# A change to a kernel

A Trainium2 kernel in Tile. Each change is traced through the code before it is run; then its result is given, and at the end why.

## The inputs

From the reference program:

~~~python
D_MODEL = 1024
BATCH = 1
SEQ = 256
DEPTH = 2
N_EVEN = (DEPTH + 1) // 2
N_ODD = DEPTH // 2
EPS = 1e-6
GLA_HEADS = 4
GLA_DK = 64
GLA_DV = 128
GLA_RANK = 16
GLA_TAU = 16.0
GLA_CHUNK = 64
GLA_QK = GLA_HEADS * GLA_DK
GLA_V = GLA_HEADS * GLA_DV
SWA_HEADS = 8
SWA_KV_HEADS = 2
SWA_HEAD_DIM = 64
SWA_GROUP = SWA_HEADS // SWA_KV_HEADS
WINDOW = 128
SWA_BLOCK = 128
SWA_Q = SWA_HEADS * SWA_HEAD_DIM
SWA_KV = SWA_KV_HEADS * SWA_HEAD_DIM
N_BUCKETS = 32
MAX_DISTANCE = 128
IN_SPLITS = (GLA_QK, GLA_QK, GLA_V, GLA_V, GLA_RANK, SWA_Q, SWA_KV, SWA_KV)
IN_COLS = GLA_QK + GLA_QK + GLA_V + GLA_V + GLA_RANK + SWA_Q + SWA_KV + SWA_KV
MIX_OUT = GLA_V + SWA_Q
POOL_WINDOWS = (2, 4, 8, 16)
POOL_GROUP = D_MODEL // 4
D_FF = 4 * D_MODEL
DEPTH_2 = 1
PLE_DIM = 256
MOBA_HEADS = 8
MOBA_HEAD_DIM = D_MODEL // 16
MOBA_WIDTH = MOBA_HEADS * MOBA_HEAD_DIM
MOBA_BLOCK = 256
MOBA_TOPK = 3
MOBA_Q_CHUNK = 64
RET_HEADS = 4
RET_HEAD_DIM = D_MODEL // 8
RET_CHUNK = 256
def setup_inputs(seed=0):
    out = dict(first_inputs(seed))
    for name, value in second_inputs(seed + 1).items():
        if name != "x":
            out[name + "_2"] = value
    return out
def setup_inputs(seed=0):
    import zlib
    import numpy as np
    out = dict(_drawn_inputs(seed))
    spreads = {}
    factors = {'gla_b_gate': 6.075,
     'gla_norm_w': 5.666,
     'attn_sinks': 8.0,
     'attn_norm_2': 3.161,
     'ret_norm_2': 7.448,
     'ffn_norm_2': 11.904,
     'conv_b_2': 31.371,
     'ple_norm_2': 200.0,
     'final_norm_2': 23.822,
     'p_2': 8.0,
     'w_ple_2': 8.0,
     'w_ple_gate_2': 8.0}
    for name, (base, spread) in spreads.items():
        noise = np.random.default_rng([zlib.crc32(name.encode()), seed]).standard_normal(out[name].shape)
        drawn = base * np.exp(spread * noise) if base else spread * noise
        out[name] = __import__('jax').numpy.asarray(drawn.astype(out[name].dtype))
    for name, factor in factors.items():
        out[name] = (out[name] * factor).astype(out[name].dtype)
    return out
~~~

## The kernel

This version passes the check below. Parts that the changes do not touch are left out, as marked.

~~~python
from contextlib import ExitStack
import numpy as np
import concourse.bass as bass
import concourse.tile as tile
from concourse import mybir
from concourse.masks import make_identity
from concourse._compat import with_exitstack
F32 = mybir.dt.float32
F32R = mybir.dt.float32r
BF16 = mybir.dt.bfloat16
I32 = mybir.dt.int32
AF = mybir.ActivationFunctionType
ALU = mybir.AluOpType
AX = mybir.AxisListType
P = 128
S = 256
D = 1024
KC = 8
# ... lines 19 to 28 left out
def bform(w, nper=2 * P):
    k, n = w.shape
    u = n // nper
    return w.reshape(k // P, P, u, nper).transpose(2, 1, 0, 3).reshape(u, P, (k // P) * nper)
# ... lines 33 to 52 left out
def constants():
# ... lines 54 to 66 left out
    sm = np.ones((P, 2 * S), np.float32)
# ... lines 68 to 77 left out
    dec = np.where(t >= 0, np.exp(log_g[None, :, None] * np.maximum(t, 0)), 0.0) * P ** -0.5
    out["decay"] = dec.reshape(P, 4 * 2 * P).astype(np.float32)
# ... lines 80 to 86 left out
def pack(inputs):
# ... lines 88 to 113 left out
    gq, gk, gv, gg, glr, sq, sk, sv = (
        w[:, :256], w[:, 256:512], w[:, 512:1024], w[:, 1024:1536], w[:, 1536:1552], w[:, 1552:2064], w[:, 2064:2192], w[:, 2192:2320],
    )
    sqh = sq.reshape(D, 2, 4, 64).transpose(0, 2, 1, 3).reshape(D, 512)
    out["wa"] = kform(np.concatenate([gv, gg], axis=1), 2)
    out["wb"] = kform(np.concatenate([gq, gk, sk, sv, sqh[:, :128], glr, np.zeros((D, 112), np.float32)], axis=1), 2)
    out["wsq1"] = bform(sqh[:, 128:256], P)[0]
    out["wsq2"] = bform(sqh[:, 256:512])[0]
# ... lines 122 to 125 left out
    out["w1"] = np.stack([bform(a["mlp_w1"][l]) for l in range(2)])
    out["w2"] = np.stack([kform(a["mlp_w2"][l], 2) for l in range(2)])
# ... lines 128 to 130 left out
    out["w_qk"] = np.concatenate([bform(mq), bform(mk), bform(rq), bform(rk)], axis=0)
# ... lines 132 to 134 left out
    out["w_ug"] = bform(ug.reshape(D, 22 * 256))
# ... lines 136 to 143 left out
class Job:
    def __init__(self, load, parts):
        self.load, self.parts = load, list(parts)
# ... lines 147 to 158 left out
class Net:
    E = 4
    R = 4
    def __init__(self, ctx, tc, a, out):
# ... lines 163 to 168 left out
        self.hp = pool("acts", 2)
# ... lines 170 to 173 left out
        self.bgq = []
# ... lines 175 to 178 left out
    def by_hand(self):
        return self.tc.manual_schedule(engines={mybir.EngineType.DVE, mybir.EngineType.Activation})
    def table(self, name="natural_log_exp_and_others"):
        self.tc.keep_in_program_order(self.nc.scalar.preload_act_table_set(name))
# ... lines 183 to 185 left out
    def g(self, shape, name="g", dtype=F32):
        n = int(np.prod(shape[1:]))
        assert n <= (2048 if dtype == BF16 else 1024)
        t = self.gp.tile([shape[0], n], dtype, tag="g", name=self.name(name))
        if len(shape) == 2:
            return t
        if len(shape) == 3:
            return t.rearrange("p (a b) -> p a b", a=shape[1])
        return t.rearrange("p (a b c) -> p a b c", a=shape[1], b=shape[2])
    def sm(self, n, name="s"):
        return self.tp.tile([P, 16], F32, tag="sm", name=self.name(name))[:, :n]
    def bank(self, name="bk"):
        return self.wkp.tile([P, 512], F32, tag="wk", name=self.name(name))
    def accs(self):
        return [self.accp.tile([P, D], F32, tag="acc", name=self.name("acc")) for _ in range(2)]
    def dma(self, out, in_):
        self.nc.sync.dma_start(out, in_)
    def col(self, name, i=None):
        at, n = COL[name]
        return self.colpack[:, at : at + n] if i is None else self.colpack[:, at + i : at + i + 1]
# ... lines 206 to 209 left out
    def bg(self, n=1, ahead=1):
        for _ in range(n):
            if not self.bgq:
                return
            for j in self.bgq[:ahead]:
                j.fetch()
            self.bgq[0].parts.pop(0)()
            if not self.bgq[0].parts:
                self.bgq.pop(0)
    def prefetch(self, ahead):
        for j in self.bgq[:ahead]:
            j.fetch()
    def take(self, job, ahead=1):
        while job in self.bgq:
            self.bg(1, ahead)
        return job.w
# ... lines 226 to 233 left out
    def split(self, hi, lo, src):
        self.nc.scalar.copy(hi, src)
# ... lines 236 to 241 left out
    def unit_halves(self, raws, k):
        tile = lambda s: self.wp.tile([P, HALF], F32R, tag="half", name=self.name(s))
        parts = [(raw, tile("hi"), tile("lo")) for raw in raws]
        upper = lambda r, h, l: lambda: self.nc.scalar.copy(h, r)
# ... lines 246 to 253 left out
    def mm3(self, out, l, r, start, stop):
        mm = self.nc.tensor.matmul
        mm(out, l[0], r[0], start=start, stop=False, skip_group_check=True)
        mm(out, l[1], r[0], start=False, stop=False, skip_group_check=True)
        mm(out, l[0], r[1], start=False, stop=stop, skip_group_check=True)
    def aform(self, out, xT, w, tb, ks, first, last, c0=0):
        n = out.shape[-1]
        ts = slice(tb * P, tb * P + P)
        for i, (kx, kw) in enumerate(ks):
            for c in range(0, n, 512):
                e = min(n, c + 512)
                self.mm3(
                    out[:, c:e],
                    (xT[0][:, kx, ts], xT[1][:, kx, ts]),
# ... lines 268 to 271 left out
    def bform(self, out, xT, w, c, ks, first, last):
        for i, (kx, kw) in enumerate(ks):
            self.mm3(
                out,
                w.chunk(kw, c, c + P),
                (xT[0][:, kx, :], xT[1][:, kx, :]),
                first and i == 0,
                last and i == len(ks) - 1,
            )
    def acts(self, name="hT"):
        return (
            self.hp.tile([P, KC, S], F32R, tag="hh", name=self.name(name)),
            self.hp.tile([P, KC, S], F32R, tag="hl", name=self.name(name)),
        )
    def rsig(self, out, ms, scale, eps):
        t = self.sm(int(np.prod(out.shape[1:])), "ln")
        if len(out.shape) == 3:
            t = t.rearrange("p (a b) -> p a b", a=out.shape[1])
        self.nc.scalar.activation(t, ms, AF.Ln, bias=eps, scale=scale)
        self.nc.scalar.activation(out, t, AF.Exp, scale=-0.5)
    def squares(self, src, vector=False):
        junk = self.g([P, D], "junk")
        t = self.sm(1, "st")
        if vector:
            self.nc.vector.scalar_tensor_tensor(junk, src, 1.0, src, ALU.mult, ALU.mult, accum_out=t)
# ... lines 297 to 299 left out
    def root(self, t):
        r = self.sm(1, "r")
# ... lines 302 to 305 left out
    def diag(self, r):
        t = self.dgp.tile([P, P], F32, tag="dg", name=self.name("dg"))
        self.nc.vector.tensor_scalar_mul(t, self.ident, r)
        return t
    def chain(self, tb, xT, A, B=None, x=None, r=None, how="d"):
# ... lines 311 to 316 left out
        else:
            xn = self.g([P, D], "xn")
            for h in range(2):
# ... lines 320 to 322 left out
                else:
                    nc.scalar.activation(xn[:, hs], x[:, hs], AF.Copy, scale=r)
        def turn(together=False, shared=False):
            splits = []
            for h in range(2):
                b = self.bank("tr").rearrange("p (a b) -> p a b", a=4)
                for i in range(4):
# ... lines 330 to 333 left out
                    else:
                        nc.tensor.transpose(b[:, i], xn[:, at], self.ident)
                v = self.g([P, 4, P], "v")
                if B is None:
                    nc.vector.tensor_mul(v, b, A[:, 4 * h : 4 * h + 4, None].to_broadcast([P, 4, P]))
                else:
                    for i in range(4):
                        kc = 4 * h + i
                        a_, b_ = A[:, kc : kc + 1], B[:, kc : kc + 1]
                        if h and shared:
                            nc.vector.tensor_scalar(v[:, i], b[:, i], a_, b_, op0=ALU.mult, op1=ALU.add)
                        else:
                            nc.scalar.activation(v[:, i], b[:, i], AF.Identity, scale=a_, bias=b_)
                dst = (slice(None), slice(4 * h, 4 * h + 4), slice(tb * P, tb * P + P))
                splits.append(lambda dst=dst, v=v: self.split(xT[0][dst], xT[1][dst], v))
# ... lines 349 to 353 left out
    def update(self, tb, acc, G=None):
# ... lines 355 to 364 left out
    def gated(self, tb, acc, G):
# ... lines 366 to 369 left out
        def add(h):
            x = self.x[tb][:, h * 512 : h * 512 + 512]
            nc.vector.tensor_add(x, x, ts[h])
        return mul, add
    def ada(self, l, j, gscale=None):
# ... lines 375 to 379 left out
        def ss(kc, t, w):
            nc.vector.scalar_tensor_tensor(w, w, 1.0, self.crow, ALU.mult, ALU.mult, accum_out=o.raw[:, t, kc : kc + 1])
        def ab(k0, k1):
            s = slice(k0, k1)
            t = self.sm(k1 - k0, "t")
            nc.vector.tensor_add(t, o.raw[:, 1, s], self.col(f"bsc{l}{j}")[:, s])
            nc.vector.scalar_tensor_tensor(o.A[:, s], t, 1.0, self.col(f"nw{l}{j}")[:, s], ALU.add, ALU.mult)
            nc.vector.tensor_add(o.B[:, s], o.raw[:, 0, s], self.col(f"bsh{l}{j}")[:, s])
# ... lines 388 to 396 left out
        def row_job(key, i, src, bias):
            def load():
                if i == 0:
                    o.acc[key] = self.ap.tile([P, D], F32, tag="acc", name=self.name("racc"))
                    nc.gpsimd.memset(o.acc[key], 0.0)
                    nc.gpsimd.dma_start(o.acc[key][0:1, :], bias)
                job.w = self.fetch(src[i])
            def part(t):
                w = job.w[t]
                kc = 2 * i + t
                nc.vector.scalar_tensor_tensor(o.acc[key], w, self.ccol[:, kc : kc + 1], o.acc[key], ALU.mult, ALU.add)
            job = Job(load, [lambda: part(0), lambda: part(1)])
            return job
        def fin(key, done):
            parts = [self.g([P, D], "gs", F32R) for _ in range(2)]
            self.split(*parts, o.acc[key])
            for h in range(2):
                hs = slice(h * 512, h * 512 + 512)
                b = self.bank("gb")
# ... lines 416 to 418 left out
        def gate_done(hs, b):
# ... lines 420 to 423 left out
            if gscale is None:
                nc.scalar.copy(o.G[:, hs], b)
            else:
                nc.vector.tensor_mul(o.G[:, hs], b, o.gs[:, hs])
        def shift_done(hs, b):
            if hs.start == 0:
                o.Brow = self.g([P, D], "Brow")
            nc.scalar.copy(o.Brow[:, hs], b)
        def scale_done(hs, b):
            if hs.start == 0:
                o.Arow = self.row(self.r_nw10, D, "Arow")
            nc.vector.scalar_tensor_tensor(o.Arow[:, hs], b, 1.0, o.Arow[:, hs], ALU.add, ALU.mult)
        o.acc = {}
        o.ss, o.ab = ss, ab
        rows = lambda key, src, bias: [row_job(key, i, src, bias) for i in range(4)]
# ... lines 439 to 442 left out
        o.g_fin = lambda: fin("g", gate_done)
# ... lines 444 to 446 left out
    def finals(self, accs, xT, units, mid, end, first=True):
        ws = [u() for u, _ in units]
        while self.bgq:
            self.bg()
        for tb in range(2):
            for i, (w, (_, ks)) in enumerate(zip(ws, units)):
                xt = xT(i) if callable(xT) else xT
                self.aform(accs[tb], xt, w, tb, ks, first and i == 0, i == len(units) - 1)
            (end if tb else mid)()
    def tok_split(self, src, xT, kc0, tb, scale=None):
        b = self.bank("mt")
        for i in range(4):
            self.nc.tensor.transpose(b[:, i * P : i * P + P], src[:, i * P : i * P + P], self.ident)
        dst = (slice(None), slice(kc0, kc0 + 4), slice(tb * P, tb * P + P))
        b = b.rearrange("p (a b) -> p a b", a=4)
        if scale is None:
            self.split(xT[0][dst], xT[1][dst], b)
        else:
            hi, lo = xT[0][dst], xT[1][dst]
            self.nc.scalar.activation(hi, b, AF.Identity, scale=scale)
            self.nc.vector.scalar_tensor_tensor(lo, b, scale, hi.bitcast(F32), ALU.mult, ALU.subtract)
    def setup(self):
        nc, a = self.nc, self.a
        cp = self.cp
        self.ident = cp.tile([P, P], F32, name="ident")
        make_identity(nc, self.ident)
# ... lines 473 to 475 left out
        nc.scalar.copy(self.ones_r, ones)
# ... lines 477 to 485 left out
        for tb in range(2):
            t = cp.tile([P, D], F32, name=f"x{tb}")
            self.dma(t, a["x"][tb * P : tb * P + P])
            self.x.append(t)
        nc.scalar.activation(self.crow, self.crow, AF.Silu)
        self.ccol = cp.tile([P, KC], F32, name="ccol")
        nc.scalar.activation(self.ccol, self.col("c"), AF.Silu)
        self.table()
# ... lines 494 to 498 left out
    def scores(self, tb, q, k, bias, nsink, order, fill=0):
# ... lines 500 to 503 left out
        nm = self.sm(8, "nm")
        den = self.sm(8, "den")
        for p0 in range(0, 8, per):
            hh = order[p0 : p0 + per]
            hs = slice(hh[0], hh[-1] + 1, hh[1] - hh[0])
            b = self.bank("sc").rearrange("p (a b) -> p a b", a=per)
            bias(b, hh, nk, lambda h: (q(h, tb), k(h, nk)))
            m = self.sm(per, "m")
# ... lines 512 to 514 left out
            else:
                nc.vector.scalar_tensor_tensor(nm[:, hs], m, -1.0, nsink[:, hs], ALU.mult, ALU.min)
            self.bg(fill, 3)
            for i, h in enumerate(hh):
                nc.scalar.activation(
                    s[(p0 + i) // 4][:, (p0 + i) % 4, :nk], b[:, i], AF.Exp, bias=nm[:, h : h + 1], accum_out=den[:, h : h + 1]
                )
        if nsink is not None:
            es = self.sm(8, "es")
            nc.vector.tensor_sub(es, nm, nsink)
            nc.scalar.activation(es, es, AF.Exp)
            nc.vector.tensor_add(den, den, es)
        rd = self.sm(8, "rd")
        nc.vector.reciprocal(rd, den)
        return s, rd
    def values(self, tb, state, v, order):
        nc = self.nc
        s, rd = state
        pTs = []
        for hg in range(2):
            pT = self.g([P, tb + 1, 4, P], "pT")
            pTs.append(pT)
            for kb in range(tb + 1):
                b = self.bank("pt").rearrange("p (a b) -> p a b", a=4)
                for i in range(4):
                    nc.tensor.transpose(b[:, i], s[hg][:, i, kb * P : kb * P + P], self.ident)
                nc.scalar.copy(pT[:, kb], b)
        def products():
            o = self.bank("o").rearrange("p (h d) -> p h d", h=8)
            for p in range(8):
                h = order[p]
# ... lines 546 to 548 left out
            nc.vector.tensor_mul(ow.rearrange("p (h d) -> p h d", h=8), o, rd[:, :, None].to_broadcast([P, 8, 64]))
            return ow
        return products
    def hybrid_start(self, ad):
# ... lines 553 to 567 left out
        jobs += self.bgq
        self.bgq = jobs
# ... lines 570 to 575 left out
        xT = self.acts("h0")
# ... lines 577 to 579 left out
        for tb in range(2):
            nc.vector.tensor_scalar_mul(xn[tb], self.x[tb], rs[tb])
        def turn(h):
            for tb in range(2):
                b = self.bank("tr")
                for i in range(4):
                    kc = 4 * h + i
                    nc.tensor.transpose(b[:, i * P : i * P + P], xn[tb][:, kc * P : kc * P + P], self.ident)
                nc.scalar.copy(xnT[h][:, :, tb * P : tb * P + P], b.rearrange("p (a b) -> p a b", a=4))
        def mod(kc):
            job = self.bgq.pop(0)
            assert job is mods[kc]
            for t in range(2):
                ad.ss(kc, t, job.w[t])
            self.prefetch(4)
            ad.ab(kc, kc + 1)
            v = self.g([P, S], "v")
            nc.scalar.activation(
                v, xnT[kc // 4][:, kc % 4], AF.Identity, scale=ad.A[:, kc : kc + 1], bias=ad.B[:, kc : kc + 1]
            )
            nc.scalar.copy(xT[0][:, kc], v)
            return lambda: nc.vector.tensor_sub(xT[1][:, kc], v, xT[0][:, kc].bitcast(F32))
        def weights(job, low):
            assert self.bgq.pop(0) is job
# ... lines 604 to 607 left out
            self.prefetch(4)
            return job.w
        def upper(job):
            job.upper[0]()
            job.upper[1]()
        turn(0)
        accs = self.accs()
        low = mod(0)
        upper(was[0])
        wa = weights(was[0], low)
        turn(1)
        b = self.bank("rb")
        nc.tensor.matmul(b[:8, :384], rb, oh, start=True, stop=True)
        rbd = self.g([8, 384], "rbd")
        nc.scalar.copy(rbd, b[:8, :384])
        scr = self.dp.tile([8, 384], F32, name="scr")
        banks = [self.bank("fm").rearrange("p (a b) -> p a b", a=2) for _ in range(4)]
        for i in range(4):
            if i:
                low = mod(2 * i)
                upper(was[i])
                low2 = mod(2 * i + 1)
                upper(wbs[i])
                low()
                wa = weights(was[i], low2)
            for tb in range(2):
                self.aform(accs[tb], xT, wa, tb, [(2 * i, 0)], i == 0, False)
            low = None
            if i == 0:
                low = mod(1)
                upper(wbs[0])
            wb = weights(wbs[i], low)
            for tb in range(2):
                self.aform(accs[tb], xT, wa, tb, [(2 * i + 1, 1)], False, i == 3)
            if i == 1:
                self.dma(scr, rbd)
                o.sink = self.row(self.r_sink, 8, "sink")
            if i == 2:
                o.wg = self.g([16, S], "wg")
                self.dma(o.wg, a["gla_wg"])
                o.smask = self.g([P, 512], "smask")
                self.dma(o.smask, a["smask"])
                o.cmask = self.cp.tile([P, P], I32, name="cmask")
                self.dma(o.cmask, a["cmask"])
                o.flip = self.cp.tile([P, P], F32, name="flip")
                self.dma(o.flip, a["flip"])
                o.bias = [self.g([P, 4, S], "bias") for _ in range(2)]
# ... lines 655 to 660 stand in the diff
                    o.glr = self.cp.tile([16, S], F32, name="glr")
                    nc.scalar.copy(o.glr, banks[3][:16, 1])
                    o.sq = self.g([P, 4, S], "sq")
                    nc.scalar.activation(o.sq[:, 0], banks[3][:, 0], AF.Copy, scale=0.125)
                if i == 3 and f == 4:
                    for t in range(2):
                        nc.tensor.matmul(banks[3][:, t], o.wg[:, t * P : t * P + P], o.glr, start=True, stop=True)
        nc.vector.tensor_scalar_mul(o.sink, o.sink, -1.0)
        o.xT, o.accs, o.banks = xT, accs, banks
        return o
    def hybrid(self, ad, nxt, mid, end):
        nc, a = self.nc, self.a
        jsq = [self.unit_job(a["wsq1"], KC, 1024), self.unit_job(a["wsq2"], KC)]
        jwo = [self.unit_job(a["w_out"][u], 2) for u in range(4)]
        g, m = ad.g_jobs(), nxt.s_jobs()
        self.bgq = jsq + g[:2] + jwo[:2] + g[2:] + jwo[2:] + m
        with self.tc.manual_schedule(engines={mybir.EngineType.DVE, mybir.EngineType.Activation, mybir.EngineType.SP}):
            o = self.hybrid_start(ad)
        xT, accs0, banks = o.xT, o.accs, o.banks
# ... lines 680 to 749 stand in the diff
                lambda h, tb: sq[half(h), h % 4, tb * P : tb * P + P],
                lambda h, nk: skT[half(h), 0, :nk],
                window,
                sink,
                order,
                fill,
# ... lines 756 to 774 stand in the diff
                hp = slice(hf * 64, hf * 64 + 64)
                b = self.bank("at")[:, :S].rearrange("p (h i) -> p h i", h=2)
# ... lines 777 to 785 stand in the diff
                hp, blk = (h % 2) * 64, h // 2
                nc.tensor.matmul(
                    b[hp : hp + 64, blk], ke[ps, c // 2, blk, hp : hp + 64], gv[ps, c // 2, h * P : h * P + P], start=True, stop=True
                )
            t = self.g([P, 2, P], "st")
            if c == 0:
                nc.vector.tensor_copy(t, b)
# ... lines 793 to 803 stand in the diff
            ss = self.sm(4, "ss").rearrange("p (a b) -> p a b", a=2)
            cs_ = [c for c in (2 * tb, 2 * tb + 1) if c > 0]
            os_ = []
            for hf in range(2):
                hp = slice(hf * 64, hf * 64 + 64)
                o = self.bank("og")[:, :S].rearrange("p (h e) -> p h e", h=2)
                os_.append(o)
                for blk in range(2):
                    h = 2 * blk + hf
                    nc.tensor.matmul(o[:, blk], aT[:, hf, blk], gv[:, tb, h * P : h * P + P], start=True, stop=False, skip_group_check=True)
# ... lines 814 to 820 stand in the diff
            self.bg(fill, 3)
            r = self.sm(4, "r").rearrange("p (a b) -> p a b", a=2)
            self.rsig(r, ss, 1.0 / P, self.eps)
            g4 = gw[:, tb].rearrange("p (a b e) -> p a b e", a=2, b=2)
            for hf in range(2):
                for blk in range(2):
                    nc.vector.scalar_tensor_tensor(
# ... lines 828 to 863 stand in the diff
        end(accs)
    def pooling(self, ad):
        nc, a = self.nc, self.a
        o = Ada()
        pT = self.acts("pl")
        band = [self.g([P, 2, 4, P], "band"), self.g([P, 1, 4, P], "band")]
        src = a["band"].rearrange("p (b g t) -> p b g t", b=3, g=4)
        self.dma(band[0], src[:, :2])
        self.dma(band[1], src[:, 2:])
        ht = []
        def load():
            upper, lower, o.w = self.unit_halves(self.fetch(a["pool_w"]), 8)
            o.acc = self.accs()
            for f in upper:
                f()
            def rest():
                for f in lower:
                    f()
            return rest
        halves = [slice(i * 512, i * 512 + 512) for i in range(2)]
        def scaled(tb):
            h = self.g([P, D], "ht")
            ht.append(h)
            for hs in halves:
                nc.vector.tensor_mul(h[:, hs], self.x[tb][:, hs], ad.Arow[:, hs])
        def norm(tb, r):
            for hs in halves:
                nc.vector.scalar_tensor_tensor(ht[tb][:, hs], ht[tb][:, hs], r, ad.Brow[:, hs], ALU.mult, ALU.add)
        def pool(tb):
            ts = slice(tb * P, tb * P + P)
            bs = [self.bank("pl").rearrange("p (a b) -> p a b", a=4) for _ in range(2)]
            for src in range(tb + 1):
                for kc in range(8):
                    f, g = slice(kc * P, kc * P + P), kc // 2
                    m = band[0][:, tb, g] if src == tb else band[1][:, 0, g]
                    nc.tensor.matmul(
                        bs[kc // 4][:, kc % 4], ht[src][:, f], m, start=src == 0 and kc % 4 == 0, stop=src == tb, skip_group_check=True
                    )
            def split(i):
                ks = slice(4 * i, 4 * i + 4)
                self.split(pT[0][:, ks, ts], pT[1][:, ks, ts], bs[i])
            return split
        def mix(tb):
            for g in range(4):
                self.aform(o.acc[tb][:, g * S : g * S + S], pT, o.w, tb, [(k, k) for k in (2 * g, 2 * g + 1)], True, True)
        o.load, o.scaled, o.norm, o.pool, o.mix = load, scaled, norm, pool, mix
        return o
    def entry(self, srcs, xT):
        nc = self.nc
        allk = [(k, k) for k in range(KC)]
# ... lines 914 to 931 left out
        def run(tb, post=None, between=None):
            n = len(srcs)
            t = self.g([P, n, S], "tok")
            tok.append(t)
            for u, w in enumerate(o.ws):
                if between and tb == 0 and u == n - 1:
                    between()
                b = self.bank("en")
                self.aform(b[:, :S], xT, w, tb, allk, True, True)
                nc.scalar.copy(t[:, u], b[:, :S])
# ... lines 942 to 947 left out
        def fin(u, post):
            b = self.bank("et")
            for f in range(2):
                for tb in range(2):
                    c = f * S + tb * P
                    nc.tensor.transpose(b[:, c : c + P], tok[tb][:, u, f * P : f * P + P], self.ident)
# ... lines 954 to 956 left out
    def mlp(self, l, xT, en, mid, end):
        nc, a = self.nc, self.a
        allk = [(k, k) for k in range(KC)]
        E, R = self.E, self.R
# ... lines 961 to 968 left out
        def up(u):
            w = self.unit(a["w1"][l, u], KC)
            b = self.bank("up")
            for f in range(2):
                self.bform(b[:, f * S : f * S + S], xT, w, f * P, allk, True, True)
            return b
        first = []
        en.run(1, post, lambda: first.append(up(E)))
        accs = None
        down = lambda d: self.unit(a["w2"][l, d], 2)
        ks = [(0, 0), (1, 1)]
        for u in range(E, 16):
# ... lines 981 to 987 left out
            self.bg(3 + d % 2 if l == 0 else 4)
# ... lines 989 to 991 left out
    def mixer2_entry(self, xT):
# ... lines 993 to 998 left out
        def run(tb, between=None):
            for u in range(4):
                if between and u == 3:
                    between()
                self.aform(o.accs[tb], xT, o.ws[u], tb, [(2 * u, 0), (2 * u + 1, 1)], u == 0, u == 3)
            nc.scalar.copy(o.mv[:, tb], o.accs[tb][:, :512])
# ... lines 1005 to 1007 left out
    def mixer2(self, xT, en, mid, end):
        nc, a = self.nc, self.a
        allk = [(k, k) for k in range(KC)]
# ... lines 1011 to 1016 left out
        nc.scalar.copy(dist, t)
        t = self.g([P, 8, P], "slopes")
        self.dma(t, a["slopes"].rearrange("p (h q) -> p h q", h=8))
        nc.scalar.copy(slopes, t)
        def project(dst, i, j, scale=1.0):
            w = self.unit(a["w_qk"][2 * i + j], KC)
            b = self.bank("qk").rearrange("p (a b) -> p a b", a=2)
            for f in range(2):
                self.bform(b[:, f], xT, w, f * P, allk, True, True)
            nc.scalar.activation(dst[:, 2 * j : 2 * j + 2], b, AF.Copy, scale=scale)
# ... lines 1027 to 1031 left out
        mT = self.acts("m2")
        half = lambda h: slice((h % 2) * 64, (h % 2) * 64 + 64)
        def alibi(b, hh, nk, qk):
            for i, h in enumerate(hh):
                nc.tensor.matmul(b[:, i], *qk(h), start=True, stop=False, skip_group_check=True)
                nc.tensor.matmul(b[:, i], slopes[:, h], dist[:, S - nk :], start=False, stop=True, skip_group_check=True)
        order = [0, 2, 4, 6, 1, 3, 5, 7]
        def m_scores(tb):
            return self.scores(
# ... lines 1041 to 1045 left out
                order,
            )
        def m_values(tb, st):
            ow = self.values(tb, st, lambda h, kb: mv[:, kb, h * 64 : h * 64 + 64], order)()
            self.tok_split(ow, mT, 0, tb)
        rq, rk = self.g([P, 4, S], "rq"), self.g([P, 4, S], "rk")
        dec = self.g([P, 4, S], "dec")
        self.dma(dec, a["decay"].rearrange("p (h t) -> p h t", h=4))
        s0 = m_scores(0)
        project(rq, 2, 0)
        m_values(0, s0)
        s1 = m_scores(1)
        project(rq, 2, 1)
        project(rk, 3, 0)
        m_values(1, s1)
# ... lines 1061 to 1063 left out
        for hg in range(2):
            b = self.bank("rs").rearrange("p (a b) -> p a b", a=2)
# ... lines 1066 to 1068 left out
            nc.vector.tensor_mul(p0[:, 2 * hg : 2 * hg + 2], b, dec[:, 2 * hg : 2 * hg + 2])
        p1 = self.g([P, 4, P], "p1")
        b = self.bank("rs").rearrange("p (a b) -> p a b", a=4)
        for h in range(4):
            nc.tensor.matmul(b[:, h], rk[:, h, P:], rq[:, h, P:], start=True, stop=True)
        nc.vector.tensor_mul(p1, b, dec[:, :, :P])
        ws = [self.unit(a["w_rg"][u], 4) for u in range(2)]
        gw = self.g([P, 2, 512], "rgw")
        def gate(tb):
            b = self.bank("rg")
            for u in range(2):
                self.aform(b, xT, ws[u], tb, [(4 * u + k, k) for k in range(4)], u == 0, u == 1)
            nc.scalar.activation(gw[:, tb], b, AF.Silu)
            nc.vector.tensor_mul(gw[:, tb], gw[:, tb], rn)
        def retention(tb):
            o = self.bank("ro").rearrange("p (h e) -> p h e", h=4)
# ... lines 1085 to 1090 left out
            for h in range(4):
                st = self.sm(6, "bn")
                nc.vector.bn_stats(st, o[:, h])
                nc.vector.bn_aggr(mvr[:, h], st)
            r = self.sm(4, "r")
            self.rsig(r, mvr[:, :, 1], 1.0, self.gn_eps)
            orr = self.g([P, 512], "orr")
            for h in range(4):
                nc.vector.tensor_scalar(
                    orr[:, h * P : h * P + P], o[:, h], mvr[:, h, 0:1], r[:, h : h + 1], op0=ALU.subtract, op1=ALU.mult
                )
            nc.vector.tensor_mul(orr, orr, gw[:, tb])
# ... lines 1103 to 1105 left out
        self.table()
        rets = [retention(0), retention(1)]
        accs = self.accs()
        for tb in range(2):
            self.tok_split(rets[tb], mT, 4, tb)
        units = [(lambda u=u: self.unit(a["w_out_2"][u], 2), [(2 * u, 0), (2 * u + 1, 1)]) for u in range(4)]
        self.finals(accs, mT, units, lambda: mid(accs), lambda: end(accs))
    def ffn(self, xT, en, mid, end):
        nc, a = self.nc, self.a
        allk = [(k, k) for k in range(KC)]
        sT = [None] * 11
        def post(j, b):
            up, gt = b[:, :S], b[:, S:]
            u = self.g([P, S], "u")
            nc.scalar.activation(u, up, AF.Identity, bias=self.col("cb", j), scale=self.col("cw2", j))
            nc.vector.scalar_tensor_tensor(u[:, 1:], up[:, : S - 1], self.col("cw1", j), u[:, 1:], ALU.mult, ALU.add)
            nc.vector.scalar_tensor_tensor(u[:, 2:], up[:, : S - 2], self.col("cw0", j), u[:, 2:], ALU.mult, ALU.add)
# ... lines 1123 to 1129 left out
        def up(j):
            w = self.unit(a["w_ug"][j], KC)
            b = self.bank("up")
            for f in range(2):
                self.bform(b[:, f * S : f * S + S], xT, w, f * P, allk, True, True)
            return b
        E, R = 4, 4
        first = []
        self.table("gelu_apprx_tanh_and_others")
        en.run(1, post, lambda: first.append(up(E)))
        accs = None
# ... lines 1141 to 1152 left out
        self.table()
# ... lines 1154 to 1156 left out
    def per_layer(self):
# ... lines 1158 to 1165 left out
        def half(tb):
            for h in range(2):
                hs = slice(h * 512, h * 512 + 512)
                b = self.bank("ple")
                self.aform(b, pT, w, tb, [(0, 0), (1, 1)], True, True, hs.start)
                nc.scalar.copy(out[tb][:, hs], b)
        return out, half
    def run(self):
        nc, a = self.nc, self.a
        self.setup()
        ad = {(l, j): self.ada(l, j, self.r_pool if (l, j) == (1, 0) else None) for l in range(2) for j in range(2)}
        E = self.E
        def link(chain, en, fill=0):
            turn = chain(1)
            en.load()
            def between():
                turn()
                self.bg(fill, 2)
            en.run(0, between=between)
        h1 = self.acts("h1")
        e1 = self.entry([a["w1"][0, u] for u in range(E)], h1)
        def c1(tb, accs):
            self.update(tb, accs[tb], ad[0, 0].G)
            return self.chain(tb, h1, ad[0, 1].A, ad[0, 1].B, how="m")
        d = ad[1, 0]
        def end1(accs):
            fin = lambda f: Job(None, [f])
            self.bgq = (
                ad[0, 1].g_jobs()
                + d.p_jobs()
                + [fin(ad[0, 1].g_fin)]
# ... lines 1197 to 1200 left out
                + ad[1, 1].s_jobs()
                + [fin(d.g_fin)]
            )
            link(lambda tb: c1(tb, accs), e1, 6)
        self.hybrid(ad[0, 0], ad[0, 1], lambda accs: c1(0, accs)(), end1)
        box = {}
        def mid(accs):
            pl = box["pl"] = self.pooling(d)
            with self.by_hand():
                self.update(0, accs[0], ad[0, 1].G)
                sq = self.squares(self.x[0])
                pl.scaled(0)
                r = self.root(sq)
# ... lines 1214 to 1216 left out
        def end(accs):
            pl = box["pl"]
            h3 = box["h3"] = self.acts("h3")
            e3 = box["e3"] = self.entry([a["w1"][1, u] for u in range(E)], h3)
            e3.fetch()
            G, A, B = d.G, ad[1, 1].A, ad[1, 1].B
            with self.by_hand():
                e3.upper(0)
                mul, add = self.gated(1, accs[1], ad[0, 1].G)
# ... lines 1226 to 1231 left out
                add(0)
                add(1)
                sq = self.squares(self.x[1])
                pl.scaled(1)
                r = self.root(sq)
                e3.upper(1)
                mul, add = self.gated(0, pl.acc[0], G)
# ... lines 1239 to 1241 left out
                add(0)
                split = pl.pool(1)
                split(0)
                add(1)
                split(1)
                pl.mix(1)
                sq = self.squares(self.x[0])
                e3.lower(0, 0)
                turn = self.chain(0, h3, A, B, self.x[0], self.root(sq), "d")
                e3.lower(0, 1)
                e3.upper(2)
                e3.lower(1, 0)
                turn(True, True)
                e3.lower(1, 1)
                mul, add = self.gated(1, pl.acc[1], G)
                mul(0)
                mul(1)
                e3.lower(2)
                e3.upper(3)
                add(0)
                add(1)
                sq = self.squares(self.x[1])
                e3.lower(3)
                turn = self.chain(1, h3, A, B, self.x[1], self.root(sq), "d")
            e3.run(0, between=turn)
        self.mlp(0, h1, e1, mid, end)
        self.bgq = ad[1, 1].g_jobs() + [Job(None, [lambda: None, ad[1, 1].g_fin])]
        def c4(tb, accs):
            self.update(tb, accs[tb], ad[1, 1].G)
# ... lines 1271 to 1277 left out
            rr = self.sm(1, "rr")
            nc.vector.scalar_tensor_tensor(rr, q, r, r, ALU.mult, ALU.mult)
            r2 = self.sm(1, "r2")
            self.rsig(r2, rr, 1.0 / D, self.eps)
            nc.vector.tensor_mul(r2, r2, r)
            turn = self.chain(tb, box["h4"], self.col("attn"), None, y, r2, how="s")
            nc.vector.tensor_scalar_mul(x, y, r)
            return turn
        def mid4(accs):
            box["h4"] = self.acts("h4")
# ... lines 1288 to 1290 left out
        self.mlp(1, box["h3"], box["e3"], mid4, lambda accs: link(lambda tb: c4(tb, accs), box["e4"]))
        def c5(tb, accs):
            self.update(tb, accs[tb])
            return self.chain(tb, box["h5"], self.col("ffn"), how="m")
        def mid5(accs):
            box["h5"] = self.acts("h5")
# ... lines 1297 to 1304 left out
        def c6(tb, accs):
            self.update(tb, accs[tb])
            return self.chain(tb, box["h6"], self.col("ple"), how="s")
        def mid6(accs):
            box["h6"] = self.acts("h6")
            box["fin2"] = self.row(self.r_fin2, D, "fin2")
            c6(0, accs)()
        def end6(accs):
            ws = [self.unit(a["w_pg"][u], 2) for u in range(4)]
            class Gate:
                def __init__(g, tb, at, n):
                    g.tb, g.n, g.hs = tb, n, slice(at, at + n)
                    g.b = self.bank("pg")[:, :n]
# ... lines 1318 to 1322 left out
                def add(g):
# ... lines 1324 to 1331 left out
            def out(tb, o, ss):
                t, r = self.sm(1, "t"), self.sm(1, "r")
                nc.vector.tensor_reduce(t, ss, axis=AX.X, op=ALU.add)
                self.rsig(r, t, 1.0 / D, self.eps)
                for h in range(2):
# ... lines 1337 to 1339 left out
                    else:
                        nc.scalar.activation(o[:, hs], o[:, hs], AF.Copy, scale=r)
# ... lines 1342 to 1344 left out
            with self.by_hand():
                os_ = [self.g([P, D], "o") for _ in range(2)]
                ss = [self.sm(2, "ss"), self.sm(3, "ss")]
                self.table("sigmoid_and_others")
                g0[0].sigmoid()
                g0[0].add()
# ... lines 1351 to 1354 left out
                g0[1].add()
                g0[1].sums(ss[0][:, 1:2])
                g0[1].scaled(os_[0])
                self.table()
                out(0, os_[0], ss[0])
                self.table("sigmoid_and_others")
# ... lines 1361 to 1363 left out
                g1[0].add()
# ... lines 1365 to 1367 left out
                g1[1].add()
                g1[2].sigmoid()
                self.table()
                sums(1)
                g1[2].add()
# ... lines 1373 to 1393 left out
~~~

## The check

Each version is built for the chip and then run in the instruction-level simulator with its race detector on. The run must end, and the outputs must be finite and agree with the reference within bounds. A version can fail by a data race, a semaphore race, a deadlock, NaN or inf, wrong values, a read of memory that it has not written, or a refusal by the build. The simulator fills memory that was never written with NaN and refuses most reads of bytes that still belong to an earlier tile. Tile gives a tile its slot at its first write; tiles of one tag take their slots in the order in which the code first writes them, while other ready work may be reordered; a deadlock over slots is found when the kernel is built.

## Change 1, to the kernel above

~~~diff
--- before.py
+++ after.py
@@ -655,6 +655,12 @@
                 for t in range(2):
                     by_query = bass.AP(tensor=scr.tensor, offset=scr.offset + 4 * t * 384, ap=[[1, P], [384, 4], [1, S]])
                     self.dma(o.bias[t], by_query)
+            if i == 3:
+                o.gw = self.g([P, 2, 512], "gw")
+                self.table("silu_and_others")
+                for tb in range(2):
+                    nc.scalar.activation(o.gw[:, tb], accs[tb][:, 512:], AF.Silu)
+                self.table()
             for f in (7, 6, 5, 4, 3, 2, 1, 0):
                 self.bform(banks[f // 2][:, f % 2], xT, wb, f * P, [(2 * i, 0), (2 * i + 1, 1)], i == 0 and f % 2 == 1, i == 3)
                 if i == 3 and f == 6:
@@ -680,70 +686,31 @@
         wg, smask, cmask, sink, flip, bias = o.wg, o.smask, o.cmask, o.sink, o.flip, o.bias
         allk = [(k, k) for k in range(KC)]
         sq, lg = o.sq, banks[3]
-        w1 = self.take(jsq[0], 3)
+        gw = o.gw
+        gv = self.g([P, 2, 512], "gv")
         skT = self.g([P, 2, S], "skv")
-        nc.scalar.copy(skT, banks[2])
         az = self.g([P, 2, S], "az")
         la = self.g([P, 2, S], "la")
-        gv = self.g([P, 2, 512], "gv")
-        gw = self.g([P, 2, 512], "gw")
-        for tb in range(2):
-            nc.vector.tensor_copy(gv[:, tb], accs0[tb][:, :512])
-        w2 = self.take(jsq[1], 3)
-        for b in range(2):
-            nc.scalar.activation(az[:, b], lg[:, b], AF.Abs, bias=self.col("bg", b))
-            nc.vector.tensor_scalar(la[:, b], lg[:, b], self.col("bg", b), 0.0, op0=ALU.add, op1=ALU.min)
-        nc.scalar.activation(az, az, AF.Exp, scale=-1.0)
-        nc.scalar.activation(az, az, AF.Ln, bias=1.0)
-        self.bg(2, 3)
-        nc.vector.tensor_sub(la, la, az)
+        cs = self.g([P, 2 * S], "cs")
+        k_sb = self.g([P, 2, S], "gk")
+        q_sb = self.g([P, 2, S], "gq")
+        e1, e2, e3f = (self.g([P, 2 * S], f"e{i}") for i in (1, 2, 3))
         flat = lambda t: t.rearrange("p a b -> p (a b)")
-        cs = self.g([P, 2 * S], "cs")
-        nc.vector.tensor_tensor_scan(cs, smask, flat(la), 0.0, ALU.mult, ALU.add)
-        k_sb = self.g([P, 2, S], "gk")
-        nc.scalar.copy(k_sb, banks[1])
-        q_sb = self.g([P, 2, S], "gq")
-        nc.scalar.activation(q_sb, banks[0], AF.Copy, scale=0.125)
-        b = self.bank("sq")
-        self.bform(b[:, :S], xT, w1, 0, allk, True, True)
-        b2 = self.bank("sq").rearrange("p (a b) -> p a b", a=2)
-        for f in range(2):
-            self.bform(b2[:, f], xT, w2, f * P, allk, True, True)
-        cs8 = cs.rearrange("p (c t) -> p c t", c=8)
-        e3 = self.g([P, 8, 64], "e3")
-        nc.vector.tensor_sub(e3, cs8[:, :, 63:64].to_broadcast([P, 8, 64]), cs8)
-        e1 = self.g([P, 2 * S], "e1")
-        e2 = self.g([P, 2 * S], "e2")
-        nc.scalar.activation(e2, cs, AF.Exp, scale=-1.0 / 16)
-        nc.scalar.activation(e1, cs, AF.Exp, scale=1.0 / 16)
-        nc.scalar.activation(e3, e3, AF.Exp, scale=1.0 / 16)
-        dec = self.sm(8, "dec")
-        nc.scalar.activation(dec, cs8[:, :, 63], AF.Exp, scale=1.0 / 16)
-        nc.scalar.activation(sq[:, 1], b[:, :S], AF.Copy, scale=0.125)
-        self.bg(1, 3)
-        nc.vector.tensor_mul(e2, e2, flat(k_sb))
-        nc.vector.tensor_mul(e1, e1, flat(q_sb))
-        e3f = e3.rearrange("p c t -> p (c t)")
-        nc.vector.tensor_mul(e3f, e3f, flat(k_sb))
-        self.table("silu_and_others")
-        for tb in range(2):
-            nc.scalar.activation(gw[:, tb], accs0[tb][:, 512:], AF.Silu)
-        self.table()
-        nc.scalar.activation(sq[:, 2:4], b2, AF.Copy, scale=0.125)
-        self.bg(2, 3)
-        qt = e1.rearrange("p (a b) -> p a b", a=2)
-        kt = e2.rearrange("p (a b) -> p a b", a=2)
+        chunks = lambda t: t.rearrange("p (c t) -> p c t", c=8)
+        sv = self.g([P, 2, P], "sv")
+        ke = self.g([P, 2, 2, P], "ke")
+        mT = self.acts()
         aTs = []
         for tb in range(2):
             aTs.append(self.g([P, 2, 2, P], "aT"))
             nc.gpsimd.memset(aTs[tb].rearrange("p a b c -> p (a b c)"), 0.0)
         half = lambda h: slice((h // 4) * 64, (h // 4) * 64 + 64)
+        order = list(range(8))
         def window(b, hh, nk, qk):
             for i, h in enumerate(hh):
                 nc.tensor.matmul(b[:, i], *qk(h), start=i == 0, stop=False, skip_group_check=True)
             r = bias[hh[0] // 4][:, hh[0] % 4 : hh[-1] % 4 + 1, S - nk : S]
             nc.tensor.matmul(b, flip, r, start=False, stop=True, skip_group_check=True)
-        order = list(range(8))
         def win_scores(tb, fill):
             return self.scores(
                 tb,
@@ -756,19 +723,7 @@
             )
         def win_values(tb, st):
             return self.values(tb, st, lambda h, kb: sv[:, kb, half(h)], order)
-        sv = self.g([P, 2, P], "sv")
-        b = self.bank("sv")
-        for tb in range(2):
-            nc.tensor.transpose(b[:, tb * P : tb * P + P], skT[:, 1, tb * P : tb * P + P], self.ident)
-        nc.scalar.copy(sv, b[:, :S].rearrange("p (a b) -> p a b", a=2))
-        mT = self.acts("m0")
-        ke = self.g([P, 2, 2, P], "ke")
-        b = self.bank("ke").rearrange("p (t a f) -> p t a f", t=2, a=2)
-        for tb in range(2):
-            for blk in range(2):
-                nc.tensor.transpose(b[:, tb, blk], e3f[:, blk * S + tb * P : blk * S + tb * P + P], self.ident)
-        nc.scalar.copy(ke, b)
-        s0 = win_scores(0, 1)
+        qt, kt = (t.rearrange("p (a b) -> p a b", a=2) for t in (e1, e2))
         def within(tb):
             ts = slice(tb * P, tb * P + P)
             for hf in range(2):
@@ -777,9 +732,8 @@
                 for blk in range(2):
                     nc.tensor.matmul(b[:, blk], kt[hp, blk, ts], qt[hp, blk, ts], start=True, stop=True)
                 nc.vector.copy_predicated(aTs[tb][:, hf], cmask[:, None, :].to_broadcast([P, 2, P]), b)
-        within(0)
-        st = [None]
-        for c in range(3):
+        states = [None]
+        def state(c):
             b = self.bank("ds")[:, :S].rearrange("p (a e) -> p a e", a=2)
             ps = slice((c % 2) * 64, (c % 2) * 64 + 64)
             for h in range(4):
@@ -793,11 +747,9 @@
             else:
                 for blk in range(2):
                     nc.vector.scalar_tensor_tensor(
-                        t[:, blk], st[c][:, blk], dec[:, blk * 4 + c : blk * 4 + c + 1], b[:, blk], ALU.mult, ALU.add
+                        t[:, blk], states[c][:, blk], dec[:, blk * 4 + c : blk * 4 + c + 1], b[:, blk], ALU.mult, ALU.add
                     )
-            st.append(t)
-            self.bg(1, 3)
-        within(1)
+            states.append(t)
         def outputs(tb, fill):
             aT = aTs[tb]
             og = self.g([P, 2, 2, P], "og")
@@ -814,7 +766,7 @@
                     for c in cs_:
                         cp_ = slice((c % 2) * 64, (c % 2) * 64 + 64)
                         nc.tensor.matmul(
-                            o[cp_, blk], qt[hp, blk, c * 64 : c * 64 + 64], st[c][hp, blk], start=False, stop=c == cs_[-1], skip_group_check=True
+                            o[cp_, blk], qt[hp, blk, c * 64 : c * 64 + 64], states[c][hp, blk], start=False, stop=c == cs_[-1], skip_group_check=True
                         )
                 for blk in range(2):
                     nc.scalar.activation(og[:, blk, hf], o[:, blk], AF.Square, accum_out=ss[:, blk, hf : hf + 1])
@@ -828,36 +780,85 @@
                         og[:, blk, hf], os_[hf][:, blk], r[:, blk, hf : hf + 1], g4[:, blk, hf], ALU.mult, ALU.mult
                     )
             return og.rearrange("p a b e -> p (a b e)")
-        ow0 = win_values(0, s0)
-        s1 = win_scores(1, 1)
-        accs = self.accs()
-        og0 = outputs(0, 1)
-        self.bg(1, 3)
-        ow0 = ow0()
-        self.tok_split(og0, mT, 0, 0, self.col("gnw"))
-        self.bg(1, 3)
-        self.tok_split(ow0, mT, 4, 0)
         ws = []
         def product(tb, u):
             if tb == 0:
                 ws.append(self.take(jwo[u], 3))
             self.aform(accs[tb], mT, ws[u], tb, [(2 * u, 0), (2 * u + 1, 1)], u == 0, u == 3)
-        product(0, 0)
-        og1 = outputs(1, 2)
-        self.bg(2, 3)
-        product(0, 1)
-        ow1 = win_values(1, s1)
-        self.bg(2, 3)
-        product(0, 2)
-        self.tok_split(og1, mT, 0, 1, self.col("gnw"))
-        self.bg(2, 3)
-        ow1 = ow1()
-        product(0, 3)
-        self.tok_split(ow1, mT, 4, 1)
-        self.bg(2, 3)
-        while self.bgq:
+        with self.by_hand():
+            w1 = self.take(jsq[0], 3)
+            for tb in range(2):
+                nc.vector.tensor_copy(gv[:, tb], accs0[tb][:, :512])
+            w2 = self.take(jsq[1], 3)
+            for b in range(2):
+                nc.scalar.activation(az[:, b], lg[:, b], AF.Abs, bias=self.col("bg", b))
+                nc.vector.tensor_scalar(la[:, b], lg[:, b], self.col("bg", b), 0.0, op0=ALU.add, op1=ALU.min)
+            nc.scalar.activation(az, az, AF.Exp, scale=-1.0)
+            nc.scalar.activation(az, az, AF.Ln, bias=1.0)
+            nc.scalar.copy(skT, banks[2])
+            nc.scalar.copy(k_sb, banks[1])
             self.bg(1, 3)
-        ad.g_fin()
+            nc.vector.tensor_sub(la, la, az)
+            nc.vector.tensor_tensor_scan(cs, smask, flat(la), 0.0, ALU.mult, ALU.add)
+            nc.scalar.activation(q_sb, banks[0], AF.Copy, scale=0.125)
+            b = self.bank("sq")
+            self.bform(b[:, :S], xT, w1, 0, allk, True, True)
+            b2 = self.bank("sq").rearrange("p (a b) -> p a b", a=2)
+            for f in range(2):
+                self.bform(b2[:, f], xT, w2, f * P, allk, True, True)
+            nc.vector.tensor_sub(chunks(e3f), chunks(cs)[:, :, 63:64].to_broadcast([P, 8, 64]), chunks(cs))
+            nc.scalar.activation(e2, cs, AF.Exp, scale=-1.0 / 16)
+            nc.scalar.activation(e1, cs, AF.Exp, scale=1.0 / 16)
+            nc.scalar.activation(e3f, e3f, AF.Exp, scale=1.0 / 16)
+            dec = self.sm(8, "dec")
+            nc.scalar.activation(dec, chunks(cs)[:, :, 63], AF.Exp, scale=1.0 / 16)
+            self.bg(1, 3)
+            nc.vector.tensor_mul(e2, e2, flat(k_sb))
+            nc.vector.tensor_mul(e1, e1, flat(q_sb))
+            nc.vector.tensor_mul(e3f, e3f, flat(k_sb))
+            nc.scalar.activation(sq[:, 1], b[:, :S], AF.Copy, scale=0.125)
+            self.bg(2, 3)
+            b = self.bank("sv")
+            for tb in range(2):
+                nc.tensor.transpose(b[:, tb * P : tb * P + P], skT[:, 1, tb * P : tb * P + P], self.ident)
+            nc.scalar.copy(sv, b[:, :S].rearrange("p (a b) -> p a b", a=2))
+            nc.scalar.activation(sq[:, 2:4], b2, AF.Copy, scale=0.125)
+            within(0)
+            b = self.bank("ke").rearrange("p (t a f) -> p t a f", t=2, a=2)
+            for tb in range(2):
+                for blk in range(2):
+                    nc.tensor.transpose(b[:, tb, blk], e3f[:, blk * S + tb * P : blk * S + tb * P + P], self.ident)
+            nc.scalar.copy(ke, b)
+            s0 = win_scores(0, 1)
+            within(1)
+            for c in range(3):
+                state(c)
+                self.bg(1, 3)
+            ow0 = win_values(0, s0)
+            s1 = win_scores(1, 1)
+            accs = self.accs()
+            og0 = outputs(0, 1)
+            self.bg(1, 3)
+            ow0 = ow0()
+            self.tok_split(og0, mT, 0, 0, self.col("gnw"))
+            self.bg(1, 3)
+            self.tok_split(ow0, mT, 1, 0)
+            product(0, 0)
+            og1 = outputs(1, 2)
+            self.bg(2, 3)
+            product(0, 1)
+            ow1 = win_values(1, s1)
+            self.bg(2, 3)
+            product(0, 2)
+            self.tok_split(og1, mT, 0, 1, self.col("gnw"))
+            self.bg(2, 3)
+            ow1 = ow1()
+            product(0, 3)
+            self.tok_split(ow1, mT, 1, 1)
+            self.bg(2, 3)
+            while self.bgq:
+                self.bg(1, 3)
+            ad.g_fin()
         mid(accs)
         for u in range(4):
             product(1, u)
~~~

### Trace

1. Hunks in order.
 - Hunk 1 (`hybrid_start`): at `i == 3` it adds `o.gw` (tag `g`), two activation-table switches, and two Silu reads of `accs[tb][:, 512:]`.
 - Hunk 2 (`hybrid` head): it takes `gw` from `o`. It moves the declarations of `gv`, `skT`, `az`, `la`, `cs`, `k_sb`, `q_sb`, `e1`, `e2`, `e3f`, `sv`, `ke`, `mT` (tags `g`, `hh`, `hl`) and the `aTs` memsets to the front, and removes the straight-line work.
 - Hunk 3: it removes the `sv`, `ke` and `s0` work between the function definitions and defines `qt`, `kt` from `e1`, `e2`.
 - Hunks 4 to 6: the state loop becomes `state(c)`, and `st` becomes `states`.
 - Hunk 7: the schedule is rewritten inside `with self.by_hand():`. Banks of tag `wk` are taken in a new order, and the chunk starts of two `tok_split` calls change from 4 to 1.

2. The early Silu. Do the accumulators hold final sums there? For `i == 3`, the second `aform` of each `tb` is called with `False, i == 3`, so its last product carries `stop`, and it stands above the new block. The reads follow in code order, and Tile orders a PSUM read after the TensorE write. ScalarE may read PSUM and writes SBUF fp32 here. Columns 512 to 1023 are the `gg` half of `wa`, as in the removed lines. The later `tensor_copy(gv...)` reads the other half. This closes on `if i == 3:` following the `aform` loop.

3. Table sets. `self.table("silu_and_others")` precedes the two Silu calls and `self.table()` follows them. Both go through `keep_in_program_order`, in a block that schedules Activation by hand. The following ACT work in `hybrid` is Abs, Exp, Ln, Copy, Square and Identity under the restored set. This closes on the second `self.table()`.

4. Renamed and moved values. `e3f` is `[P, 512]`. `chunks(e3f)` views it as 8 by 64, matching `chunks(cs)[:, :, 63:64].to_broadcast([P, 8, 64])`. `dec` is assigned in the `with` block before `state(c)` runs, so the closure finds it, and `accs` is assigned before `product(0, 0)`. The first state trip, c = 0, copies `b` to `t` and appends `states[1]`. Trips c = 1 and c = 2 read `states[1]` and `states[2]`. `outputs(0, 1)` reads `states[1]`. `outputs(1, 2)` reads `states[2]` and `states[3]`. All exist before their reads.

5. The `copy_predicated` targets. Each `aTs[tb]` is zeroed by `nc.gpsimd.memset` on SBUF before `within(0)` and `within(1)`. `kt` and `qt` are views of `e2` and `e1`, whose last writes, the `tensor_mul` lines, precede `within(0)`. This closes.

6. Bank order. The four `fm` banks are read by `az`/`la` (bank 3), `skT` (bank 2), `k_sb` (bank 1) and `q_sb` (bank 0), all in code before `self.bank("sq")` is first written. The banks `b`, `b2` and `sv` are then open together. `sq[:, 1]` empties the first before `sv` is written, and `b2` is drained before `within(0)`. Does rebinding `b` to the `sv` bank lose the first `sq` bank? No, `sq[:, 1]` has read it already. No cycle appears: each holder is drained by an earlier line. The pool depths are left out, so the count of `g` slots cannot be formed. The early `aT` memsets hold two of those slots longer, which stays a residual risk.

7. The chunk starts. `mT` is `[P, KC, S]` with KC = 8. `tok_split` writes `dst = (slice(None), slice(kc0, kc0 + 4), slice(tb * P, tb * P + P))`. For tb = 0:
 - `self.tok_split(og0, mT, 0, 0, self.col("gnw"))` writes chunks 0, 1, 2, 3.
 - `self.tok_split(ow0, mT, 1, 0)` writes chunks 1, 2, 3, 4.
 The second overwrites three chunks of the linear-attention half. Tile orders this as write after write, so it is not a race. Chunks written in all are 0 to 4, and 5, 6, 7 are not written.

8. Are chunks 5 to 7 read? `product(tb, u)` calls `aform` with `[(2 * u, 0), (2 * u + 1, 1)]`, and `aform` passes `xT[0][:, kx, ts]` and `xT[1][:, kx, ts]` to `mm3`.
 - u = 0 reads chunks 0, 1, both written.
 - u = 1 reads chunks 2, 3, written with window data.
 - u = 2 reads chunk 4, which is written, and chunk 5, which is not.
 - u = 3 reads chunks 6, 7, neither written.
 For tb = 1, `self.tok_split(og1, mT, 0, 1, ...)` and `self.tok_split(ow1, mT, 1, 1)` leave the same hole in columns 128 to 255.

9. Could another line fill those chunks? In `hybrid` the printed uses of `mT` are the four `tok_split` calls and `product`. No memset touches it. Job parts run by `self.bg` write `o.raw`, `o.A`, `o.B`, a small tile `t`, `o.acc` and staged weights, none of which is `mT`. The left-out `split` takes explicit destinations `xT[0][dst]`, `xT[1][dst]`, so it has the same four-chunk range.

10. What do the unwritten bytes hold? `acts` draws `hh` and `hl` from `pool("acts", 2)`. The tile named `h0` is written first. `h1` is created earlier in `run`, but its first write comes later, in `c1`. `mT` gets its slot at its first write, `tok_split(og0, ...)`. By then the last reader of `h0`, the `bform` calls on banks `sq`, stands well behind in code. So `mT` gets either the slot `h0` used, whose bytes in chunks 5 to 7 still belong to that earlier tile and whose read the simulator refuses, or the second slot, which no earlier tile printed here has written and which holds the NaN fill. In both cases the first illegal access is the matmul of `product(0, 2)` on chunk 5.

11. Ranking. The read of chunk 5 in `product(0, 2)` occurs on every schedule, before `mid(accs)` and far before any output. The overwrite of chunks 1 to 3 would by itself give wrong values, but it only shows in the final comparison. NaN would be the consequence if the read were let through from a fresh slot. Slot shortage in tag `g` is only a possibility resting on left-out pool sizes. The forecast is a read of `mT` memory that no instruction wrote for that tile.

Verdict before the run: it reads memory that it has not written, or goes out of bounds (chance of passing: 2 in 100).

### Result

The version read memory that it had not written, or went out of bounds.

~~~text
RuntimeError: Attempt to read data for sbuf tensor hT_143_749 (id: 160) accessed memory that's uninitialized
~~~

## Trying a fix

Steps 7 and 8 found it: chunks 5 to 7 of `mT` go unwritten and are read from `product(0, 2)` on. `hT_143_749` (id 160) carries the default name of `acts`, as in `mT = self.acts()`. Both window `tok_split` calls need chunk start 4 back.

~~~diff
--- before.py
+++ after.py
@@ -843,5 +843,5 @@
             self.tok_split(og0, mT, 0, 0, self.col("gnw"))
             self.bg(1, 3)
-            self.tok_split(ow0, mT, 1, 0)
+            self.tok_split(ow0, mT, 4, 0)
             product(0, 0)
             og1 = outputs(1, 2)
@@ -855,5 +855,5 @@
             ow1 = ow1()
             product(0, 3)
-            self.tok_split(ow1, mT, 1, 1)
+            self.tok_split(ow1, mT, 4, 1)
             self.bg(2, 3)
             while self.bgq:
~~~

With start 4, the two calls per token block write chunks 0 to 3 and 4 to 7, so every chunk that `product` reads is written once and the attention half no longer overwrites the other. No tile, bank or slot is added, and the build already accepted this schedule. What remains is a wrong value or race that the stopped run hid; the reordered lines of steps 2 to 6 show none. Chance of passing: 93 in 100.

The patched version passed the check.

The run confirms that chunk start 4 in both calls cures the fault; the patched version was not run on a chip. The patch gives up nothing that the change set out to do: the early Silu, the moved declarations and the hand schedule all stay. The printed code shows no other place to mend. The two edits were run together, so neither is proven alone.

## Why change 1 failed

The rule comes from the check: a plain matmul's read of bytes that the tile never had written is refused. A consumer's whole range therefore needs a writer for each token half. Before the change, starts 0 and 4 with four chunks each covered all of `KC` = 8 exactly once.

The result on a chip would be wrong too (not run). By the code the matmuls would contract whatever the slot held, and chunks 1 to 4 would pair window data with the wrong weight rows.

The trace in hindsight. The forecast of the trace was right, and steps 7 and 8 decided it.

Step 6 is false in "The banks `b`, `b2` and `sv` are then open together": in code order `sq[:, 1]` takes the last read of the first `sq` bank before `self.bank("sv")`, so in that order only `b2` is still open beside `sv`. The same step says so in its next sentences.

Step 9 rests partly on left-out lines of the jobs and of `split`; it calls `split` left out, though its head and first line are printed. Step 10's choice between the two slots likely falls on the second, since the message says "uninitialized" and names no earlier tile. The overwrite of chunks 1 to 3, named in step 11, is gone from the patched version. Step 6's doubt about `g` slots is settled as well: a deadlock over slots is found at build, the failing version got as far as a read in the simulator, and the patched version passed.

To carry over. When a change alters the start index of a fixed-length slice write into a shared tile, list the chunks written by all calls and the chunks read by the consumer, and require that every chunk read has been written for the same token half and that no call overwrites a chunk whose earlier data the consumer still needs.
